# A change to a kernel

A Trainium2 kernel in raw Bass. Each change is traced through the code before it is run; then its result is given, and at the end why.

## The inputs

From the reference program:

~~~python
D_MODEL = 1024
BATCH = 1
SEQ = 128
DEPTH = 2
DEC_BATCH = 1
DEC_SEQ = 512
PAST_LEN = 128
GRID_W = 64
NORM_EPS = 1e-6
D_FF = 4 * D_MODEL
N_EVEN = (DEPTH + 1) // 2
N_ODD = DEPTH // 2
HEAD_DIM = 64
A_HEADS = 8
A_KV_HEADS = 2
A_WIDTH = A_HEADS * HEAD_DIM
A_KV_WIDTH = A_KV_HEADS * HEAD_DIM
Q_BLOCK = 128
ROPE_THETA = 10000.0
ATTN_SCALE = HEAD_DIM ** -0.5
B_HEADS = 8
B_DK = 64
B_DV = 64
B_FDIM = B_HEADS * B_DK
B_VDIM = B_HEADS * B_DV
B_CHUNK = 64
AB_SIZES = (A_WIDTH, A_KV_WIDTH, A_KV_WIDTH, B_FDIM, B_FDIM, B_FDIM, B_VDIM, B_VDIM)
AB_IN = A_WIDTH + 2 * A_KV_WIDTH + 3 * B_FDIM + 2 * B_VDIM
AB_OUT = A_WIDTH + B_VDIM
C_N = 64
C_HEADS = D_MODEL // C_N
DECAY_LORA = 64
AAA_LORA = 64
GATE_LORA = 128
LN_X_EPS = 64e-5
kernel_name = 'hybrid_dit_gqa_hgrn2_rwkv7_step'
~~~

The reference program's inputs, by name, type and shape:

~~~text
x_prompt: float32 [1, 128, 1024]
x_sample: float32 [1, 512, 1024]
cache_attn_k: float32 [1, 1, 128, 2, 64]
cache_attn_v: float32 [1, 1, 128, 2, 64]
state_hgrn_fwd: float32 [1, 1, 8, 64, 64]
state_hgrn_bwd: float32 [1, 1, 8, 64, 64]
state_rwkv_fwd: float32 [1, 1, 16, 64, 64]
state_rwkv_bwd: float32 [1, 1, 16, 64, 64]
c: float32 [1, 1024]
c_ctx: float32 [1024]
ada_w: float32 [2, 1024, 6144]
ada_b: float32 [2, 6144]
norm1_w: float32 [2, 1024]
norm2_w: float32 [2, 1024]
ab_w_in: float32 [1, 1024, 3328]
ab_w_out: float32 [1, 1024, 1024]
attn_q_norm: float32 [1, 64]
attn_k_norm: float32 [1, 64]
hgrn_lb: float32 [2, 512]
hgrn_g_norm: float32 [1, 64]
rwkv_mix: float32 [1, 6, 1024]
rwkv_wr: float32 [1, 1024, 1024]
rwkv_wk: float32 [1, 1024, 1024]
rwkv_wv: float32 [1, 1024, 1024]
rwkv_wo: float32 [1, 1024, 1024]
rwkv_w0: float32 [1, 2, 1024]
rwkv_w1: float32 [1, 2, 1024, 64]
rwkv_w2: float32 [1, 2, 64, 1024]
rwkv_a0: float32 [1, 2, 1024]
rwkv_a1: float32 [1, 2, 1024, 64]
rwkv_a2: float32 [1, 2, 64, 1024]
rwkv_g1: float32 [1, 1024, 128]
rwkv_g2: float32 [1, 128, 1024]
rwkv_k_k: float32 [1, 1024]
rwkv_k_a: float32 [1, 1024]
rwkv_r_k: float32 [1, 16, 64]
rwkv_ln_w: float32 [1, 1024]
rwkv_ln_b: float32 [1, 1024]
mlp_w1: float32 [2, 1024, 4096]
mlp_w2: float32 [2, 4096, 1024]
~~~

## The kernel

This version passes the check below. Parts that the changes do not touch are left out, as marked.

~~~python
from contextlib import ExitStack
import numpy as np
import concourse.bass as bass
from concourse import mybir
F32 = mybir.dt.float32
F32R = mybir.dt.float32r
ALU = mybir.AluOpType
ACT = mybir.ActivationFunctionType
AXX = mybir.AxisListType.X
P = 128
D = 1024
KT = D // P
NS, NP_ = 512, 128
T = NS + NP_
# ... lines 15 to 26 left out
C_ID, C_MEAN, C_BD64, C_ROPE, C_RWKV, C_HGRN, C_SEL, C_DIAG, C_OFF, C_I64, C_SCAN, C_END = (
    0, 128, 256, 384, 512, 768, 1024, 1026, 1282, 1346, 1410, 1410 + T + 1)
def constants():
# ... lines 30 to 32 left out
    c[:, C_MEAN:C_MEAN + P] = 1.0 / D
# ... lines 34 to 56 left out
    both = np.stack([np.cos(ang), np.sin(ang)]).astype(np.float32)
    both = np.repeat(both, 2, axis=2)
    both = np.concatenate([both, both], axis=2)
# ... lines 60 to 63 left out
U_X, U_H = 0, 8
# ... lines 65 to 72 left out
HGROUPS = 4
WB = 2048
HN = T // 2
# ... lines 76 to 78 left out
M_HL = M_HH + 4 * 7 * HN
M_SUM = M_HL + 4 * 8 * HN
# ... lines 81 to 84 left out
def program(nc, a, o):
    with ExitStack() as ctx:
# ... lines 87 to 92 left out
        PC = sb("param_cols", [P, 3, P])
        ADAS = sb("ada", [P, LAYERS, 48, 2])
        SC = sb("silu_c", [P, 2, KT])[:, :, :]
        SCW = sb("silu_c_rows", [P, KT, 32])[:, :, :]
# ... lines 97 to 99 left out
        EPSC = sb("eps_cols", [P, 4])
        NGATE = sb("negative_gate", [P, KT, 2])[:, :, :]
        PS = ctx.enter_context(nc.psum_tensor("psum", [P, 8, 512], F32))
        sems = {}
        def S(name):
            if name not in sems:
                sems[name] = ctx.enter_context(nc.semaphore(name))
            return sems[name]
        def unit(u, n=1):
            return AR[:, u * T:(u + n) * T] if n == 1 else AR[:, u * T:(u + n) * T].rearrange("p (u t) -> p u t", u=n)
        def flat(off, n):
            return AR[:, off:off + n]
        def pair(b, n=T):
            return PS[:, b:b + 2, :].rearrange("p b n -> p (b n)")[:, 0:n]
        def con(c, n=P):
            return CON[:, c:c + n]
        ident = con(C_ID)
        bd64 = con(C_BD64)
        GROUPS = ((0, NS), (NS, NP_))
# ... lines 119 to 123 left out
        def mm(out, lhsT, rhs, start=True, stop=True, shared=False):
            return nc.tensor.matmul(out, lhsT, rhs, start=start, stop=stop, skip_group_check=shared)
# ... lines 126 to 132 left out
        V, A, G = nc.vector, nc.scalar, nc.gpsimd
        def log_exp_tables():
            A.preload_act_table_set("natural_log_exp_and_others")
        def cols(w, c0, n):
            return w[:, c0:c0 + n].rearrange("(k p) n -> p k n", p=P)
# ... lines 138 to 191 left out
        def load_blocks(sp, name, after=lambda i: None, skip=0):
            for i, (w, kt, n, _) in enumerate(stages[name]):
                if i < skip:
                    continue
# ... lines 196 to 206 left out
                after(i)
# ... lines 208 to 217 left out
        def products(pe, name, act, each=None, after=lambda n: None):
            n = first_tile[name]
            for i, (_, kt, cn, tiles) in enumerate(stages[name]):
# ... lines 221 to 223 left out
                for kind, j, _x in tiles:
# ... lines 225 to 227 left out
                    for k in range(kt):
# ... lines 229 to 231 left out
                        if n in fast_of:
# ... lines 233 to 240 left out
                            last = mm(PS[:, pb + 1, 0:NP_], w[:, k, 128 * j:128 * j + 128], act(i, k)[:, NS:T], **se)
                        elif kind == "cm":
                            lw = w[:, k, 128 * j:128 * j + 128]
                            mm(PS[:, pb, 0:NS], lw, act(i, k)[:, 0:NS], **se)
                            last = mm(PS[:, pb + 1, 0:NP_], lw, act(i, k)[:, NS:T], **se)
                        elif kind == "tm":
                            last = mm(PS[:, pb, 0:cn], act(i, k)[:, 128 * _x:128 * _x + 128], w[:, k, :], **se)
                        else:
                            last = mm(PS[:, pb, 0:128], act(i, k)[:, 128 * _x:128 * _x + 128], w[:, k, 128:256], **se)
                    last.then_inc(S("tile_product"), 1)
                    after(n)
# ... lines 252 to 293 left out
                return PROJ_W[q % 2], PROJ_W[2 if q % 2 == 0 else 3 + half],                     lambda k: PROJ_H[half][:, k, 0:NS], lambda k: PROJ_L[half][:, k, 0:NS], x0
            w = OUT_W[int(name[-1])]
            l = int(name[-1])
            return w[q % 2], w[2 + q % 2], lambda k: OUT_H[l][k], lambda k: OUT_L[l][k], x0
        def fast_raw(f):
            n, i, j = fast_n[f]
            name = next(x for x in FAST if first_tile[x] <= n < first_tile[x] + sum(len(b[3]) for b in stages[x]))
            b = first_block[name] + i
            return name, n, b, slot(b, KT, stages[name][i][2])[:, :, 128 * j:128 * j + 128]
        def fast_high(act, f):
            name, n, b, raw = fast_raw(f)
            act.wait_ge(loaded(b), loaded_at[b])
            if f - fast_first[name] >= 2:
                act.wait_ge(S("tile_product"), fast_n[f - 2][0] + 1)
            A.activation(fast_operands(name, n)[0], raw, ACT.Copy).then_inc(S("fast_high"), 1)
        def fast_low(dve, f):
            name, n, _b, raw = fast_raw(f)
            w = fast_operands(name, n)
            dve.wait_ge(S("fast_high"), f + 1)
            V.tensor_tensor(w[1], raw, w[0], ALU.subtract).then_inc(S("fast_low"), 1)
        def tile_at(name, n):
            return next(t for m, _i, t in tile_list(name) if m == n)
        AROW = flat(U_S * T, 1024).rearrange("p (s n) -> p s n", s=2)
        def late(l, b):
            return l == 1 or b >= ADA_FIRST
        LATE = [(0, b) for b in range(ADA_FIRST, 12)] + [(1, b) for b in range(12)]
        AROWS = [AROW, flat((U_S + 12) * T, 1024).rearrange("p (s n) -> p s n", s=2)]
        def ada_bank(l, b):
            return 4 if late(l, b) else 6 + b % 2
        def ada_rows_pe(pe, l, b):
            i = first_block["ada1"] + LATE.index((l, b)) if late(l, b) else first_block["ada0"] + b
            pe.wait_ge(loaded(i), loaded_at[i])
            w = slot(i, 8, 512)
            if late(l, b):
                pe.wait_ge(S("ada_cols"), 12 * l + b)
            elif b >= 2:
                pe.wait_ge(S("ada_cols"), b - 1)
            for k in range(KT):
                st = 32 * (k % 4)
                last = mm(PS[st:st + 32, ada_bank(l, b), :], SCW[:, k, :], w[:, k, :], start=k < 4, stop=k >= 4)
            last.then_inc(S("tile_product"), 1)
        def ada_turn_pe(pe, l, b):
            pe.wait_ge(S("ada_rows"), 12 * l + b + 1)
            for j in range(4):
                ins = nc.tensor.transpose(PS[:, ada_bank(l, b), 128 * j:128 * j + 128],
                                          AROWS[late(l, b)][:, b % 2, 128 * j:128 * j + 128], ident)
            ins.then_inc(S("ada_turned"), 1)
        def ada_act(act, l, b):
            act.wait_ge(S("tile_product"), (first_tile["ada1"] + LATE.index((l, b)) if late(l, b) else first_tile["ada0"] + b) + 1)
            if b >= 2:
                act.wait_ge(S("ada_turned"), 12 * l + b - 1)
            A.activation(AROWS[late(l, b)][:, b % 2, :], PS[:, ada_bank(l, b), :], ACT.Copy).then_inc(S("ada_rows"), 1)
        def ada_cols(dve, l, b):
            dve.wait_ge(S("ada_turned"), 12 * l + b + 1)
            parts = PS[:, ada_bank(l, b), :].rearrange("p (m q x) -> p m x q", m=4, q=4)[:, :, 0:2, :]
            V.tensor_reduce(ADAS[:, l, 4 * b:4 * b + 4, :], parts, AXX, ALU.add).then_inc(S("ada_cols"), 1)
        def ada_pe(pe, l):
            pe.wait_ge(S("silu_rows"), 1)
            for b in range(ADA_FIRST):
                ada_rows_pe(pe, l, b)
                if b == 1:
                    norm_pe(pe, 0)
                if b:
                    ada_turn_pe(pe, l, b - 1)
            ada_turn_pe(pe, l, ADA_FIRST - 1)
        def ada_dve(dve, step, l, b0, b1):
            ADA = ADAS[:, l, :, :]
            dve.wait_ge(S("ada_cols"), 12 * l + b1)
            m = slice(4 * b0, 4 * b1)
            bias = PC[:, 0, R_ADAB + 48 * l + 4 * b0:R_ADAB + 48 * l + 4 * b1]
            for g in range(2):
                step(V.tensor_tensor(ADA[:, m, g], ADA[:, m, g], bias, ALU.add))
            for w, (row, q) in enumerate(((R_N1, 8), (R_N2, 32))):
                if not 4 * b0 <= q < 4 * b1:
                    continue
                for g in range(2):
                    step(V.scalar_tensor_tensor(GAIN[:, 2 * l + w, :, g], ADA[:, q:q + 8, g], 1.0,
                                                PC[:, 0, row + 8 * l:row + 8 * l + 8], ALU.add, ALU.mult))
# ... lines 372 to 382 stand in the diff
                pool.wait_ge(S("norm_square"), 8 * i + k + 1)
# ... lines 384 to 394 stand in the diff
            sh = 0 if w == 0 else 24
            for k in range(KT):
                act.wait_ge(S("norm_scaled"), 8 * i + k + 1)
                if w == 1 and k >= 2:
                    act.wait_ge(S("norm_split"), 8 * (i // 2) + k - 1)
                for g, (t0, n) in enumerate(GROUPS):
                    dst = (NTMP[:, k % 2, :] if w else H[:, k, :])[:, t0:t0 + n]
                    ins = A.activation(dst, unit(U_S + 3 + k % 2)[:, t0:t0 + n], ACT.Identity,
                                       scale=GAIN[:, i, k, g:g + 1], bias=ADAS[:, i // 2, sh + k, g:g + 1])
                ins.then_inc(S("norm_out"), 1)
                if i == 2 and k:
                    scale_act(act, 0, k - 1)
        def norm_pe(pe, i):
            pe.wait_ge(S("norm_squares_added"), 6 * i + 6)
# ... lines 409 to 416 stand in the diff
            for k in which:
                dve.wait_ge(S("norm_rms"), i + 1)
                if k >= 2:
                    dve.wait_ge(S("norm_out"), 8 * i + k - 1)
                V.tensor_tensor(unit(U_S + 3 + k % 2), X[:, k, :], unit(U_S + 2), ALU.mult).then_inc(S("norm_scaled"), 1)
        def norm_dve(dve, i):
            if i == 0:
                norm_scale(dve, i, range(2, KT))
                return
# ... lines 426 to 436 stand in the diff
            if i == 1 and k == 0:
                for q in range(2):
                    dve.wait_ge(S(f"hgrn_final_out{q}"), 2 * 32)
            split(dve, "norm_high", "norm_split", NTMP[:, k % 2, :], NH[:, k, :], NL[:, k, :])
        NH = in_arena("norm_high", M_NH, [P, KT, T], F32R)[:, :, :]
        NL = in_arena("norm_low", M_NL, [P, KT, T], F32R)[:, :, :]
        NTMP = in_arena("norm_whole", M_HH, [P, 2, T])[:, :, :]
        HBH = in_arena("hidden_high", M_HH, [P, 4, 7, HN], F32R)[:, :, :, :]
        HRAW = in_arena("hidden", M_HL, [P, 4, 8, HN])[:, :, :, :]
        HBL = in_arena("hidden_low", M_HL, [P, 4, 8, HN], F32R)[:, :, :, :]
        WRAW = in_arena("weights", M_RAW, [P, 2, WB])[:, :, :]
        WHI = in_arena("weights_high", M_WH, [P, 2, WB], F32R)[:, :, :]
        WLO = in_arena("weights_low", M_WL, [P, 2, WB], F32R)[:, :, :]
        SUMS = in_arena("weight_sums", M_SUM, [P, 4, 4, P])[:, :, :, :]
        W0H, W0L = (in_arena(f"first_{x}", M_W0 + 1024 * q, [P, KT, P], F32R)[:, :, :] for q, x in enumerate(("high", "low")))
        def block_of(w, kt):
            return w.rearrange("p (k n) -> p k n", k=kt)
        BLOCKS = [(grp, kind, b) for grp in range(HGROUPS) for kind in ("up", "down") for b in range(4)]
        NBLK = len(BLOCKS)
        UPS, TILES = 4 * HGROUPS, 8 * HGROUPS
        FIRST_STEPS = [(0, 0), (0, 1)] + [s for k in range(KT - 2) for s in ((1, k), (0, k + 2))] + [(1, KT - 2), (1, KT - 1)]
        split_n = {}
        H_B11, H_B12, H_B21, H_B22, H_T1, H_T3, H_T2, H_T4 = range(8)
        W_A11, W_S1, W_S2, W_A12, W_S3, W_S4, W_A22 = range(7)
        S_OF = {W_S3: 0, W_S1: 1, W_S2: 2, W_S4: 3}
        R_OF = {W_A11: 0, W_A12: 2, W_A22: 3}
        Q_OF = {1: (W_A11, H_B11), 5: (W_S1, H_T1), 6: (W_S2, H_T2), 2: (W_A12, H_B21), 7: (W_S3, H_T3), 3: (W_S4, H_B22), 4: (W_A22, H_T4)}
        WALK = [(0, q, 0, 3) for q in (1, 5, 2, 3)] + [(0, q, 3, 4) for q in (1, 2)]
        WALK += [(0, 6, 0, 4), (0, 5, 3, 4), (0, 3, 3, 4), (0, 7, 0, 4), (1, 1, 0, 4), (0, 4, 0, 4)]
        for i in (1, 2):
            WALK += [(i, q, 0, 4) for q in (5, 6, 2, 7, 3)] + [(i + 1, 1, 0, 4), (i, 4, 0, 4)]
        WALK += [(3, q, 0, 4) for q in (5, 6, 2, 7, 3, 4)]
        DONE = [(i, q) for i, q, _k0, k1 in WALK if k1 == 4]
        PREPARED = [(0, j) for j in range(7)] + [(i + 1, Q_OF[q][0]) for i, q in DONE if i < 3]
        SUMS_DONE = [max(n for n, (i, j) in enumerate(PREPARED) if i == d and j in S_OF) + 1 for d in range(4)]
        def group_n(l, grp):
            return HGROUPS * l + grp
        def done_n(l, grp, i, q):
            return 28 * group_n(l, grp) + DONE.index((i, q)) + 1
        def prepared_n(l, grp, i, j):
            return 28 * group_n(l, grp) + PREPARED.index((i, j)) + 1
        def bank_of(i, q):
            if i == 0 and q == 3:
                return 3
            return 4 * (i % 2) + {1: 0, 6: 0, 7: 0, 4: 0, 5: 1, 3: 1, 2: 2}[q]
        def tiles_of(x, g):
            return x[:, g % 2, :].rearrange("p (j k n) -> p j k n", j=2, k=KT)
        def slots_of(x):
            return x.rearrange("p s (j k n) -> p (s j) k n", j=4, k=4)
        def quarters(g):
            return WRAW[:, g % 2, :].rearrange("p (k r n) -> p r k n", k=4, r=4)
        def split(dve, high_sem, low_sem, x, high, low):
            split_n[high_sem] = split_n.get(high_sem, 0) + 1
            V.tensor_copy(high, x).then_inc(S(high_sem), 1)
            dve.wait_ge(S(high_sem), split_n[high_sem])
            V.tensor_tensor(low, x, high, ALU.subtract).then_inc(S(low_sem), 1)
        def mlp_sp(sp, l):
            for n, (grp, kind, b) in enumerate(BLOCKS):
                g = NBLK * l + n
                if n >= 2:
                    before, what, i = BLOCKS[n - 2]
                    if what == "up":
                        sp.wait_ge(S("mlp_weights_low"), UPS * l + 4 * before + i + 1)
                    else:
                        sp.wait_ge(S("slot_low"), 28 * group_n(l, before) + max(x for x, (d, _j) in enumerate(PREPARED) if d == i) + 1)
                if kind == "up":
                    c = 1024 * grp + 256 * b
                    src = a["mlp_w1"][l][:, c:c + 256]
                else:
                    src = a["mlp_w2"][l][1024 * grp:1024 * grp + 1024, 256 * b:256 * b + 256]
                sp.dma_start(WRAW[:, g % 2, :].rearrange("p (k n) -> p k n", k=KT), src.rearrange("(k p) n -> p k n", p=P))\
                    .then_inc(S(f"mlp_loaded{g % 2}"), 16)
        def wait_loaded(eng, g):
            eng.wait_ge(S(f"mlp_loaded{g % 2}"), 16 * (g // 2 + 1))
        def mlp_pe(pe, l):
            def up(grp, b):
                g = NBLK * l + 8 * grp + b
                wh, wl = (tiles_of(x, g) for x in (WHI, WLO))
                if grp == 0 and b == 0:
                    pe.wait_ge(S("first_low"), l + 1)
                    for j, k in FIRST_STEPS:
                        if j == 0:
                            pe.wait_ge(S("norm_split"), KT * l + k + 1)
# ... lines 520 to 522 left out
                        for term, (w, x) in enumerate(((high, NH), (high, NL), (low, NH))):
                            for g2 in range(2):
                                ins = mm(PS[:, 2 * j + g2, 0:HN], w, x[:, k, HN * g2:HN * g2 + HN],
# ... lines 526 to 530 left out
                for j in range(2):
# ... lines 532 to 534 left out
                    else:
                        pe.wait_ge(S("down_evacuated"), done_n(l, grp - 1, 2, 4))
                    for k in range(KT):
                        for term, (w, x) in enumerate(((wh, NH), (wh, NL), (wl, NH))):
                            for g2 in range(2):
                                ins = mm(PS[:, 2 * j + g2, 0:HN], w[:, j, k, :], x[:, k, HN * g2:HN * g2 + HN],
                                         start=k == 0 and term == 0, stop=k == KT - 1 and term == 2)
                    ins.then_inc(S("up_product"), 1)
            def down(grp):
                h = 16 * group_n(l, grp)
                for i, q, k0, k1 in WALK:
                    slot_, o = Q_OF[q]
                    bank = bank_of(i, q)
                    if k0 == 0:
                        pe.wait_ge(S("slot_low"), prepared_n(l, grp, i, slot_))
                        if q in (6, 7, 4):
                            pe.wait_ge(S("down_evacuated"), done_n(l, grp, i, {6: 1, 7: 6, 4: 7}[q]))
                        elif q == 3 and i:
                            pe.wait_ge(S("down_evacuated"), done_n(l, grp, i, 5))
                        elif i == 0:
                            pe.wait_ge(S("up_evacuated"), TILES * l + 8 * grp + (7 if q in (1, 5) else 8))
                        elif i >= 2:
                            pe.wait_ge(S("down_evacuated"), done_n(l, grp, i - 2, 4))
                        elif group_n(l, grp):
                            pe.wait_ge(S("down_evacuated"), 28 * group_n(l, grp))
                    if i == 0:
                        last = {H_B11: 1, H_B21: 2, H_B22: 2, H_T1: 3, H_T3: 3, H_T2: 4, H_T4: 4}[o]
                        pe.wait_ge(S("hidden_split"), h + 12 + (last if k1 == 4 else 0))
                    wh, wl = (slots_of(x)[:, slot_] for x in (WHI, WLO))
                    for k in range(k0, k1):
                        xh, xl = HBH[:, k, o - (o > H_B12), :], HBL[:, k, o, :]
                        for term, (w, x) in enumerate(((wh, xh), (wh, xl), (wl, xh))):
                            ins = mm(PS[:, bank, 0:HN], w[:, k, :], x, start=k == 0 and term == 0 and (q in (1, 5, 2) or bank == 3),
# ... lines 568 to 570 left out
            for grp in range(HGROUPS):
# ... lines 572 to 576 left out
        def up_high(act, l, grp, b):
# ... lines 578 to 581 left out
            elif grp:
                act.wait_ge(S("down_product"), done_n(l, grp - 1, 3, (2, 4)[b]))
# ... lines 584 to 594 left out
        def slot_high(act, l, grp, i, j):
            wait_loaded(act, NBLK * l + 8 * grp + 4 + i)
            if i:
                q = next(q for q, (x, _o) in Q_OF.items() if x == j)
                act.wait_ge(S("down_product"), done_n(l, grp, i - 1, q))
            else:
                act.wait_ge(S("up_product"), TILES * l + 8 * grp + (6 if j < 4 else 7 if j < 6 else 8))
            if j in S_OF:
                act.wait_ge(S("weight_sums"), 3 * (4 * group_n(l, grp) + i) + {W_S3: 1, W_S1: 1, W_S2: 2, W_S4: 3}[j])
            A.activation(slots_of(WHI)[:, j], slot_raw(l, grp, i, j), ACT.Copy).then_inc(S("slot_high"), 1)
        def slot_low(dve, l, grp, i, j):
            dve.wait_ge(S("slot_high"), prepared_n(l, grp, i, j))
            V.tensor_tensor(slots_of(WLO)[:, j], slot_raw(l, grp, i, j), slots_of(WHI)[:, j], ALU.subtract)\
                .then_inc(S("slot_low"), 1)
        def weight_sums(dve, l, grp, i, part):
            g, n = NBLK * l + 8 * grp + 4 + i, 3 * (4 * group_n(l, grp) + i)
            w = quarters(g)
            if part == 0:
                wait_loaded(dve, g)
                if n:
                    dve.wait_ge(S("slot_low"), 28 * group_n(l, grp - (i == 0)) + SUMS_DONE[i - 1])
                V.tensor_tensor(SUMS[:, 0:2], w[:, 0:4:3], w[:, 1:2].broadcast_to([P, 2, 4, P]), ALU.add)\
                    .then_inc(S("weight_sums"), 1)
            else:
                dve.wait_ge(S("weight_sums"), n + part)
                V.tensor_tensor(SUMS[:, 1 + part], SUMS[:, part], w[:, (0, 2)[part - 1]], ALU.add).then_inc(S("weight_sums"), 1)
        def mlp_first_block(dve, l):
            g = NBLK * l
            wait_loaded(dve, g)
            raw = block_of(WRAW[:, g % 2, :], KT)[:, :, 0:P]
            V.tensor_copy(W0H, raw).then_inc(S("first_high"), 1)
            dve.wait_ge(S("first_high"), l + 1)
            V.tensor_tensor(W0L, raw, W0H, ALU.subtract).then_inc(S("first_low"), 1)
        def second_tile_high(act, l):
            g = NBLK * l
            raw, high = raw_tiles(g)[:, :, 1, :], tiles_of(WHI, g)[:, 1]
            A.activation(high, raw, ACT.Copy).then_inc(S("mlp_weights_high"), 1)
        def second_tile_low(dve, l):
            g = NBLK * l
            raw, high, low = raw_tiles(g)[:, :, 1, :], tiles_of(WHI, g)[:, 1], tiles_of(WLO, g)[:, 1]
            dve.wait_ge(S("mlp_weights_high"), UPS * l + 1)
            V.tensor_tensor(low, raw, high, ALU.subtract).then_inc(S("mlp_weights_low"), 1)
        def mlp_act(act, step, l):
            def hidden(grp, b, j):
                t = 8 * grp + 2 * b + j
                act.wait_ge(S("up_product"), TILES * l + t + 1)
                h = HRAW[:, b, 2 * j:2 * j + 2, :]
                A.activation(h, PS[:, 2 * j:2 * j + 2, 0:HN], ACT.Relu).then_inc(S("up_evacuated"), 1)
                act.wait_ge(S("up_evacuated"), TILES * l + t + 1)
                A.activation(h, h, ACT.Square).then_inc(S("hidden_raw"), 1)
                act.wait_ge(S("hidden_raw"), TILES * l + t + 1)
                if j == 0:
                    A.activation(HBH[:, b, 0, :], HRAW[:, b, H_B11, :], ACT.Copy).then_inc(S("hidden_high"), 1)
                else:
                    A.activation(HBH[:, b, 1:3, :], HRAW[:, b, H_B21:H_B22 + 1, :], ACT.Copy).then_inc(S("hidden_high"), 1)
            def sums_high(grp, b, part):
                act.wait_ge(S("hidden_sums"), 2 * (4 * group_n(l, grp) + b) + part + 1)
                A.activation(HBH[:, b, 3 + 2 * part:5 + 2 * part, :], HRAW[:, b, 4 + 2 * part:6 + 2 * part, :], ACT.Copy)\
                    .then_inc(S("hidden_high"), 1)
            for grp in range(HGROUPS):
                for b in range(4):
                    if b < 3:
                        up_high(act, l, grp, b + 1)
                    else:
                        for j in range(4):
                            slot_high(act, l, grp, 0, j)
                    hidden(grp, b, 0)
                    if b == 3:
                        slot_high(act, l, grp, 0, W_S3)
                        slot_high(act, l, grp, 0, W_S4)
                    hidden(grp, b, 1)
                    for part in range(2):
                        sums_high(grp, b, part)
                slot_high(act, l, grp, 0, W_A22)
                for i, q in DONE:
                    if i < 3:
                        slot_high(act, l, grp, i + 1, Q_OF[q][0])
                    elif q == 2 and grp + 1 < HGROUPS:
                        up_high(act, l, grp + 1, 0)
                    if l == 0 and grp + 1 == HGROUPS and i and q == 5:
# ... lines 675 to 682 stand in the diff
            V.tensor_scalar(NGATE, ADAS[:, l, 40:48, :], -1.0, None, ALU.mult).then_inc(S("negative_gate"), 1)
            dve.wait_ge(S("negative_gate"), l + 1)
            def hidden(grp, b):
                h, n = HRAW[:, b], 4 * group_n(l, grp) + b
                dve.wait_ge(S("hidden_raw"), TILES * l + 8 * grp + 2 * b + 2)
                V.tensor_tensor(h[:, H_T1:H_T3 + 1, :], h[:, H_B11:H_B22 + 1:3, :], h[:, H_B12:H_B12 + 1, :].broadcast_to([P, 2, HN]), ALU.subtract)\
                    .then_inc(S("hidden_sums"), 1)
                dve.wait_ge(S("hidden_sums"), 2 * n + 1)
                dve.wait_ge(S("hidden_high"), 4 * n + 1)
                V.tensor_tensor(HBL[:, b, H_B11, :], h[:, H_B11, :], HBH[:, b, 0, :], ALU.subtract).then_inc(S("hidden_split"), 1)
                step(V.scalar_tensor_tensor(h[:, H_T2, :], h[:, H_T1, :], -1.0, h[:, H_B22, :], ALU.mult, ALU.subtract))
                V.scalar_tensor_tensor(h[:, H_T4, :], h[:, H_T2, :], -1.0, h[:, H_B21, :], ALU.mult, ALU.subtract).then_inc(S("hidden_sums"), 1)
                dve.wait_ge(S("hidden_sums"), 2 * n + 2)
                dve.wait_ge(S("hidden_high"), 4 * n + 2)
                V.tensor_tensor(HBL[:, b, H_B21:H_B22 + 1, :], h[:, H_B21:H_B22 + 1, :], HBH[:, b, 1:3, :], ALU.subtract).then_inc(S("hidden_split"), 1)
                for part in range(2):
                    if b == 3 and part:
                        evacuate(grp, 0, 1)
                    dve.wait_ge(S("hidden_high"), 4 * n + 3 + part)
                    o = slice(4 + 2 * part, 6 + 2 * part)
                    V.tensor_tensor(HBL[:, b, o, :], h[:, o, :], HBH[:, b, 3 + 2 * part:5 + 2 * part, :], ALU.subtract).then_inc(S("hidden_split"), 1)
            def add(i, row, half, bank):
                m = 2 * i + row
                gate = NGATE if row else ADAS[:, l, 40:48, :]
                for g, t0, t1 in ((0, 0, HN),) if half == 0 else ((0, HN, NS), (1, NS, T)):
                    x, c = X[:, m, t0:t1], t0 - HN * half
                    ins = V.scalar_tensor_tensor(x, PS[:, bank, c:c + t1 - t0], gate[:, m, g:g + 1], x, ALU.mult, ALU.add)
                return ins
            def evacuate(grp, i, q):
                n = done_n(l, grp, i, q)
                dve.wait_ge(S("down_product"), n)
                if n > 1:
                    dve.wait_ge(S("down_evacuated"), n - 1)
                bank = bank_of(i, q)
                if i == 0 and q == 5:
                    add(i, 0, 1, bank)
                row, half = {1: (0, 0), 2: (0, 0), 6: (0, 1), 3: (0, 1), 5: (1, 1), 7: (1, 1), 4: (1, 0)}[q]
                add(i, row, half, bank).then_inc(S("down_evacuated"), 1)
            for grp in range(HGROUPS):
                for b in range(4):
                    if b < 3:
                        up_low(dve, l, grp, b + 1)
                    else:
                        for part in range(3):
                            weight_sums(dve, l, grp, 0, part)
                        for j in range(6):
                            slot_low(dve, l, grp, 0, j)
                    hidden(grp, b)
                for i, q in DONE:
                    if (i, q) != (0, 1):
                        evacuate(grp, i, q)
                    else:
                        slot_low(dve, l, grp, 0, W_A22)
                    if i < 3:
                        if q == 1:
                            weight_sums(dve, l, grp, i + 1, 0)
                        elif q in (5, 2) and DONE.index((i, q)) == 7 * i + 1:
                            weight_sums(dve, l, grp, i + 1, 1)
                            weight_sums(dve, l, grp, i + 1, 2)
                        slot_low(dve, l, grp, i + 1, Q_OF[q][0])
                    elif q == 7 and grp + 1 < HGROUPS:
                        up_low(dve, l, grp + 1, 0)
        def in_dve(dve, step):
            H = unit(U_H, 8)
            for k in range(KT):
                dve.wait_ge(S("norm_out"), k + 1)
                step(V.tensor_copy(IN_T[:, k % 2, :], H[:, k, 0:NS]))
                V.tensor_tensor(IN_L[:, k, :], H[:, k, 0:NS], IN_T[:, k % 2, :], ALU.subtract).then_inc(S("in_split"), 1)
            f0 = fast_first["in"]
            fast_low(dve, f0)
            dve.wait_ge(S("in_split"), KT)
            dve.wait_ge(S("tile_product"), fast_n[f0][0])
            for k in range(KT):
                V.tensor_copy(IN_H[:, k, 0:NS], H[:, k, 0:NS]).then_inc(S("fast_x"), 1)
            n0 = first_tile["in"]
            fast_low(dve, f0 + 1)
            for n in range(n0 + 11, n0 + 31):
                i, x = n - n0, tile_at("in", n)[2]
                if i < 30:
# ... lines 762 to 770 left out
                elif i >= 23:
                    dve.wait_ge(S("gate_sigmoid"), i - 22)
                    V.tensor_tensor(unit(x), pair(2 * (n % 2)), unit(U_S + n % 2), ALU.mult).then_inc(S("tile_evacuated"), 1)
        def out_x(name, k):
            return unit((U_MIX if name == "out0" else U_R) + k)[:, 0:NS]
        def residual_dve(dve, name, gate):
            ADA = ADAS[:, int(name[-1]), :, :]
            X = unit(U_X, 8)
# ... lines 779 to 795 left out
        def out_splits_act(act, step, name):
# ... lines 797 to 802 left out
            for k in range(KT):
                if k < 6:
                    fast_high(act, f0 + 2 + k)
                norm_square(act, i, k, "tile_evacuated", first_tile[name] + k + 1)
            norm_rms(act, step, i)
        def evac_act(act, name, func, tm_dst, after=lambda n: None, gated=lambda x: False):
            first_gated = first_tile["in"] + 23
            for n, i, (kind, j, x) in tile_list(name):
                act.wait_ge(S("tile_product"), n + 1)
                pb = 2 * (n % 2)
                if gated(x) and kind == "cm":
                    if n - first_gated >= 2:
                        act.wait_ge(S("tile_evacuated"), n - 1)
                    A.activation(unit(U_S + n % 2), pair(pb), ACT.Sigmoid).then_inc(S("gate_sigmoid"), 1)
                    if n + 2 in fast_of and fast_raw(fast_of[n + 2])[0] == name:
                        fast_high(act, fast_of[n + 2])
                    continue
                if kind == "cm":
                    ins = A.activation(unit(x), pair(pb), func(x))
# ... lines 822 to 827 left out
                after(n)
# ... lines 829 to 838 left out
        def qk_act(act, step, n):
            i = n - first_tile["in"]
            if 10 <= i < 15:
# ... lines 842 to 845 left out
                A.activation(unit(U_S + k % 2), unit(U_Q + QK_TILES[k]), ACT.Square).then_inc(S("qk_square"), 1)
            if i == 11:
                log_exp_tables()
            if 11 <= i < 16:
# ... lines 850 to 854 left out
                step(A.activation(r, pair(4), ACT.Ln, bias=EPSC[:, 0:1]))
# ... lines 856 to 868 left out
        def qk_pe(pe, n):
            i = n - first_tile["in"]
            if 11 <= i < 16:
# ... lines 872 to 877 left out
                mm(PS[:, 5, 0:NP_], bd64, sq[:, NS:T]).then_inc(S("qk_sum"), 1)
            if 13 <= i < 18:
# ... lines 880 to 883 left out
                mm(PS[:, 6, 0:NS], con(C_ROPE), unit(U_Q + QK_TILES[k])[:, 0:NS]).then_inc(S("qk_swapped"), 1)
# ... lines 885 to 908 left out
        HALF = [slice(0, 64), slice(64, 128)]
# ... lines 910 to 913 left out
        def attn_pe(pe):
            def scores(m):
# ... lines 916 to 918 left out
                for c0, n, b in ((0, NS, 0), (NS, NP_, 1)) if t < 4 else ((T, NP_, 0),):
                    for h, r in enumerate(HALF):
                        ins = mm(PS[:, 2 * h + b, 0:n], unit(U_Q + hp)[r, 128 * t:128 * t + 128], KD[r, hp // 2, c0:c0 + n])
# ... lines 922 to 954 left out
        def attn_dve(dve, step):
            def row_max(m):
                k = keys_of(ATT[m][1])
                dve.wait_ge(S("att_scores"), m + 1)
                for h in range(2):
                    st = att_small(m, h)
                    step(V.tensor_reduce(st[:, 0:1], pair(2 * h, k), AXX, ALU.max))
# ... lines 962 to 982 left out
        def attn_act(act):
            def exps(m):
# ... lines 985 to 987 left out
                for h in range(2):
                    st = att_small(m, h)
                    act.wait_ge(S("att_max"), 2 * m + h + 1)
                    A.activation(PR[m % 2][:, h, 0:k], pair(2 * h, k), ACT.Exp, scale=ATTN_SCALE, bias=st[:, 1:2],
# ... lines 992 to 1033 left out
        def hgrn_pe(pe):
# ... lines 1035 to 1092 left out
            def norm(p):
# ... lines 1094 to 1096 left out
                mm(PS[:, 7, 0:NP_], bd64, ON[:, 1, NS:T]).then_inc(S("hgrn_o_sum"), 1)
# ... lines 1098 to 1121 left out
        def hgrn_dve(dve, step):
# ... lines 1123 to 1143 left out
            def mask(m):
# ... lines 1145 to 1147 left out
                for d in range(2):
                    ins = V.tensor_tensor(HGM[:, m % 2, d, :, :], PS[:, 0:2, 128 * d:128 * d + 128],
                                          con(C_HGRN + 128 * d).unsqueeze(1).broadcast_to([P, 2, 128]), ALU.mult)
                ins.then_inc(S("hgrn_masked"), 1)
            def states(m):
# ... lines 1153 to 1160 left out
                for x in range(2):
                    if 2 * i + x == 7:
                        continue
# ... lines 1164 to 1208 left out
        def hgrn_act(act, step):
            act.wait_ge(S("kv_stored"), 32)
            def logs(p):
                if p:
                    act.wait_ge(S("hgrn_staged"), 2 * p)
                for d in range(2):
                    A.activation(HT[:, d, :], h_key(p, d), ACT.Ln).then_inc(S("hgrn_log"), 1)
# ... lines 1216 to 1233 left out
            def square(p):
                act.wait_ge(S("hgrn_o"), p + 1)
                A.activation(ON[:, 1, :], ON[:, 0, :], ACT.Square).then_inc(S("hgrn_o_square"), 1)
            def rms(p):
                act.wait_ge(S("hgrn_o_sum"), p + 1)
                step(A.activation(ON[:, 1, :], pair(6), ACT.Ln, bias=EPSC[:, 0:1]))
# ... lines 1240 to 1428 left out
        def run_iteration(n, order, tasks, side=None, aux={}):
            for entry in order:
# ... lines 1431 to 1433 left out
                if not first <= m < NB:
                    continue
# ... lines 1436 to 1462 left out
        def rwkv_pe(pe):
            before = [None]
            def wide(lhsT, rhs):
                mm(PS[:, 6, 0:NS], lhsT, rhs[:, 0:NS])
                return mm(PS[:, 7, 0:NP_], lhsT, rhs[:, NS:T])
# ... lines 1468 to 1472 left out
            def lora(w, c0, t0, n):
                for d, r in enumerate(HALF):
                    for h in range(2):
                        ins = mm(PS[HALF[h], 6 + d, c0:c0 + n], LW[r, w, 64 * h:64 * h + 64], MID[r, w, t0:t0 + n])
                return ins
            def side(item):
# ... lines 1479 to 1482 left out
                if kind in LORA:
                    pe.wait_ge(S("rwkv_weights"), 64 * (q + 1))
                    if kind == "prompt":
                        lora(0, 0, NS, NP_)
                        lora(1, NP_, NS, NP_).then_inc(S("rwkv_lora"), 1)
# ... lines 1488 to 1515 left out
                elif kind == "values":
                    for t in range(TT_):
                        ins = nc.tensor.transpose(pair(6)[:, 128 * t:128 * t + 128], RV[:, t, 128 * q:128 * q + 128], ident)
                    ins.then_inc(S("rwkv_values_psum"), 1)
            def to_token(bank, c0, lhsT, rhs):
                for hh, d, h in ALL8:
                    ins = mm(PS[HALF[d], bank + h, c0 + 64 * hh:c0 + 64 * hh + 64], lhsT[HALF[h], d, hh, :], rhs[HALF[h], d, hh, :])
                return ins
            def to_home(bank, c0, lhsT, rhs):
                for hh, d, h in ALL8:
                    ins = mm(PS[HALF[h], bank + d, c0 + 64 * hh:c0 + 64 * hh + 64], lhsT[HALF[d], h, hh, :], rhs[HALF[d], h, hh, :])
                return ins
            def on_token(bank, lhsT, rhs):
                for hh, h, d in ALL8:
                    c0 = 128 * h + 64 * hh
                    ins = mm(PS[HALF[d], bank, c0:c0 + 64], lhsT[HALF[d], h, hh, :], rhs[HALF[d], h, hh, :])
                return ins
            def from_keys(m, c0, lhsT, rhs):
                for hh, d, h, c in units_of(m):
                    ins = mm(PS[HALF[d], h, c0 + 64 * hh:c0 + 64 * hh + 64], lhsT(d, c, HALF[h]), rhs(d, c, HALF[h]))
# ... lines 1536 to 1577 left out
            def off_diagonal(m):
# ... lines 1579 to 1581 left out
                for hh, h, d in ALL8:
                    c0 = 128 * h + 64 * hh
                    last = mm(PS[HALF[d], 2, c0:c0 + 64], QO[m % 2][HALF[d], h, 0, hh, :], DD[HALF[d], h, 1, hh, :])
                    c0 = 128 * step_of(d, hh) + 64 * h
                    ins = mm(PS[HALF[d], 3, c0:c0 + 64], KB[m % 2][HALF[1 - d], h, d, hh, 0:64], UV[m % 2][HALF[1 - d], step_of(d, hh), 2 * d + h, :])
                last.then_inc(S("b_product"), 1)
# ... lines 1588 to 1652 left out
        def rwkv_act(act, step):
# ... lines 1654 to 1658 left out
            def side(item):
                kind, q = item
                if kind in LORA:
# ... lines 1662 to 1666 left out
                    for w in range(2) if kind == "prompt" else ("wa".index(kind),):
                        for d in range(2):
                            col = (R_W0, R_A0)[w] + 8 * d + q
                            bias = PC[:, 1, col:col + 1]
                            if kind == "prompt":
                                ins = A.activation((SW, AD)[w][d][:, NS:T], PS[:, 6 + d, NP_ * w:NP_ * w + NP_], ACT.Sigmoid, bias=bias)
                            else:
                                ins = A.activation((SW, AD)[w][d][:, 0:NS], PS[:, 6 + d, :], ACT.Sigmoid, bias=bias)
                    ins.then_inc(S("rwkv_sig"), 1)
                elif kind == "k_sum":
                    log_exp()
                    act.wait_ge(S("rwkv_k_max"), q + 1)
                    step(A.activation(RT, RT, ACT.Ln, scale=64.0 * LN_LIFT))
                    A.activation(RT, RT, ACT.Exp, scale=-0.5, bias=EPSC[:, 2:3]).then_inc(S("rwkv_k_rs"), 1)
# ... lines 1681 to 1690 left out
                elif kind == "mean":
                    act.wait_ge(S("rwkv_centred"), q + 1)
                    A.activation(SQ2, K[:, q, :], ACT.Square).then_inc(S("rwkv_yc_square"), 1)
                elif kind == "bonus":
                    act.wait_ge(S("rwkv_bonus_psum"), q + 1)
                    A.activation(BN[q % 2], pair(6), ACT.Copy, scale=64.0).then_inc(S("rwkv_bonus"), 1)
                elif kind == "var":
                    log_exp()
                    act.wait_ge(S("rwkv_var"), q + 1)
                    step(A.activation(RT2, pair(6), ACT.Ln, bias=EPSC[:, 1:2]))
                    A.activation(RT2, RT2, ACT.Exp, scale=-0.5).then_inc(S("rwkv_y_rs"), 1)
            def k_square(q):
                if q:
                    act.wait_ge(S("rwkv_staged"), 5 * q)
                A.activation(SQ, K[:, q, :], ACT.Square, scale=PC[:, 1, R_KK + q:R_KK + q + 1]).then_inc(S("rwkv_k_square"), 1)
# ... lines 1706 to 1764 left out
        def rwkv_dve(dve, step):
            i64 = con(C_I64, 64).unsqueeze(1).unsqueeze(1).broadcast_to([P, 2, 2, 64])
# ... lines 1767 to 1775 left out
            def k_max(q):
                dve.wait_ge(S("rwkv_k_sum"), q + 1)
                V.tensor_scalar(RT, pair(6), 1e-24 / 64, None, ALU.max).then_inc(S("rwkv_k_max"), 1)
# ... lines 1779 to 1802 left out
            def pairs_of(bank, c0, n):
                return PS[:, bank:bank + 2, c0:c0 + 2 * n].rearrange("p d (h x) -> p d h x", h=2)
            both = CON[:, C_RWKV:C_RWKV + 256].rearrange("p (d x) -> p d x", d=2)
            off = con(C_OFF, 64).unsqueeze(1).unsqueeze(1).broadcast_to([P, 2, 2, 64])
            def gram(m):
                dve.wait_ge(S("a_product"), 4 * m + A_PR["Q"])
                V.tensor_tensor(QD.rearrange("p d w h x -> p d (w h x)"), PS[:, 0:2, 0:256],
                                con(C_DIAG, 256).unsqueeze(1).broadcast_to([P, 2, 256]), ALU.mult).then_inc(S("a_vector"), 1)
# ... lines 1811 to 1846 left out
            def side(item):
# ... lines 1848 to 1850 left out
                elif kind == "mean":
                    dve.wait_ge(S("rwkv_mean"), q + 1)
                    V.tensor_tensor(K[:, q, :], YS, pair(6), ALU.subtract).then_inc(S("rwkv_centred"), 1)
                elif kind == "gate":
                    dve.wait_ge(S("rwkv_gate"), q + 1)
                    V.tensor_tensor(R[:, q, :], K[:, q, :], pair(6), ALU.mult).then_inc(S("rwkv_pair_done"), 1)
                elif kind == "values":
                    dve.wait_ge(S("rwkv_bonus"), q + 1)
                    dve.wait_ge(S("rwkv_values_psum"), q + 1)
                    V.tensor_tensor(BN[q % 2], BN[q % 2], pair(6), ALU.mult).then_inc(S("rwkv_bonus_v"), 1)
# ... lines 1861 to 1898 left out
        def rwkv_pool(pool, step):
            def units(x):
                return con(C_I64, 64)[x].unsqueeze(1).broadcast_to([x.stop - x.start, 2, 64])
            i64 = con(C_I64, 64).unsqueeze(1).unsqueeze(1).broadcast_to([P, 2, 2, 64])
# ... lines 1903 to 1921 left out
            def plus_one(m, sem, count, out, x):
                G.tensor_tensor(out, x, i64, ALU.add).then_inc(S(sem), 1)
                pool.wait_ge(S(sem), count)
# ... lines 1925 to 1980 left out
        def load_input(sp):
            sp.dma_start(con(0, C_END), a["constants"]).then_inc(S("const_loaded"), 16)
# ... lines 1983 to 2005 left out
        def setup_pe(pe):
            def turn(k):
# ... lines 2008 to 2010 left out
                for t in range(TT_):
                    ins = nc.tensor.transpose(pair(b)[:, 128 * t:128 * t + 128], XROWS[:, t, 128 * k:128 * k + 128], ident)
# ... lines 2013 to 2023 left out
        def setup_act(act, step):
            for k in range(KT):
# ... lines 2026 to 2033 left out
                A.activation(unit(U_X + k), pair(2 * (k % 2)), ACT.Copy).then_inc(S("x_in"), 1)
                if k:
                    norm_square(act, 0, k - 1, "x_in", k)
            norm_square(act, 0, KT - 1, "x_in", KT)
        def setup_dve(dve, step):
            step(V.memset(EPSC[:, 0:1], EPS))
            step(V.memset(EPSC[:, 1:2], LN_X_EPS))
            step(V.memset(EPSC[:, 2:3], LN_LIFT_BACK))
# ... lines 2042 to 2058 left out
        def out_pe(pe):
            for t in range(TT_):
                for b in range(2):
# ... lines 2062 to 2064 left out
                    for k in range(4):
                        ins = nc.tensor.transpose(PS[:, b, 128 * k:128 * k + 128],
                                                  unit(U_X + 4 * b + k)[:, 128 * t:128 * t + 128], ident)
# ... lines 2068 to 2110 left out
        def _(pe):
# ... lines 2112 to 2114 left out
            products(pe, "in", act_h, each=lambda i, k: pe.wait_ge(S("norm_out"), k + 1), after=lambda n: qk_pe(pe, n))
# ... lines 2116 to 2138 left out
        def _(dve):
# ... lines 2140 to 2143 left out
            norm_scale(dve, 0, range(2))
# ... lines 2145 to 2254 left out
~~~

## The check

Each version is built for the chip and then run in the instruction-level simulator with its race detector on. The run must end, and the outputs must be finite and agree with the reference within bounds. A version can fail by a data race, a semaphore race, a deadlock, NaN or inf, wrong values, a read of memory that it has not written, or a refusal by the build. The simulator fills memory that was never written with NaN and refuses most reads of bytes that still belong to an earlier tile. The race detector takes semaphore waits and drains, with what follows from them, as order. Queue order serves between TensorE's matmuls and transposes, except in the row-tile case below; on another engine it does not order a compute instruction's write after an earlier compute instruction's read, whatever the distance. It also counts as data races, when nothing orders them, two engines on one PSUM bank and 32-partition quadrant, reads included; two matmuls from different row tiles of one tiling mode into one bank and quadrant; and two Pool instructions in which different Q7 cores both read or both write the same 16 partitions, the cores being counted from each operand's start partition. A wait on an engine's compute instruction covers its earlier compute instructions. Most reads of SBUF or PSUM bytes last written under another tensor's name are refused, padding included.

## Change 1, to the kernel above

~~~diff
--- before.py
+++ after.py
@@ -372,11 +372,17 @@
             V.memset(SML[:, 20:21], 0.0).then_inc(S("tile_evacuated"), b1 - b0)
         norms = [0]
         NORM_AT = [(24, 25, 26), (U_S, U_S + 1, U_S + 5), (16, 17, 18), (U_S, U_S + 1, U_S + 5)]
-        def norm_square(act, i, k, ready, count):
+        def norm_square(act, i, k, ready, count, first_half=None):
             act.wait_ge(S(ready), count)
             if k >= 2:
                 act.wait_ge(S("norm_squares_added"), 6 * i + max(1, k - 2))
-            A.activation(unit(NORM_AT[i][k % 2]), unit(U_X + k), ACT.Square).then_inc(S("norm_square"), 1)
+            to, x = unit(NORM_AT[i][k % 2]), unit(U_X + k)
+            if first_half:
+                c0, after = first_half
+                A.activation(to[:, c0:T], x[:, c0:T], ACT.Square)
+                act.wait_ge(S(ready), after)
+                to, x = to[:, 0:c0], x[:, 0:c0]
+            A.activation(to, x, ACT.Square).then_inc(S("norm_square"), 1)
         def norm_pool(pool, i):
             a0, a1, total = (unit(u) for u in NORM_AT[i])
             for k in range(1, KT - 1):
@@ -384,11 +390,13 @@
                 if k > 1:
                     pool.wait_ge(S("norm_squares_added"), 6 * i + k - 1)
                 G.tensor_tensor(total, a0 if k == 1 else total, (a0, a1)[k % 2], ALU.add).then_inc(S("norm_squares_added"), 1)
+        def mean_bank(i):
+            return 2 if i == 2 else 4
         def norm_rms(act, step, i):
             log_exp_tables()
             act.wait_ge(S("norm_sum"), i + 1)
             r = unit(U_S + 2)
-            step(A.activation(r, pair(4), ACT.Ln, bias=EPSC[:, 0:1]))
+            step(A.activation(r, pair(mean_bank(i)), ACT.Ln, bias=EPSC[:, 0:1]))
             A.activation(r, r, ACT.Exp, scale=-0.5).then_inc(S("norm_rms"), 1)
         def norm_act(act, step, i, w):
             H = unit(U_H, 8)
@@ -409,8 +417,9 @@
             for x, last in ((unit(NORM_AT[i][2]), False), (unit(NORM_AT[i][1]), True)):
                 if last:
                     pe.wait_ge(S("norm_square"), 8 * i + 8)
-                mm(PS[:, 4, 0:NS], con(C_MEAN), x[:, 0:NS], start=not last, stop=last)
-                ins = mm(PS[:, 5, 0:NP_], con(C_MEAN), x[:, NS:T], start=not last, stop=last)
+                b = mean_bank(i)
+                mm(PS[:, b, 0:NS], con(C_MEAN), x[:, 0:NS], start=not last, stop=last)
+                ins = mm(PS[:, b + 1, 0:NP_], con(C_MEAN), x[:, NS:T], start=not last, stop=last)
             ins.then_inc(S("norm_sum"), 1)
         def norm_scale(dve, i, which):
             X = unit(U_X, 8)
@@ -426,11 +435,12 @@
             norm_scale(dve, i, range(2))
             for k in range(KT):
                 if i == 2:
+                    norm_scale(dve, i, range(k + 2, min(k + 3, KT)))
                     mix_dve(dve, None, 0, k)
-                else:
-                    norm_split(dve, i, k)
-                    if k == 0:
-                        second_tile_low(dve, i // 2)
+                    continue
+                norm_split(dve, i, k)
+                if k == 0:
+                    second_tile_low(dve, i // 2)
                 norm_scale(dve, i, range(k + 2, min(k + 3, KT)))
         def norm_split(dve, i, k):
             dve.wait_ge(S("norm_out"), 8 * i + k + 1)
@@ -675,8 +685,9 @@
                         for k in (2 * i - 2, 2 * i - 1):
                             norm_square(act, 2, k, "down_evacuated", done_n(l, grp, i - 1, 4))
             if l == 0:
-                for k in (KT - 2, KT - 1):
-                    norm_square(act, 2, k, "down_evacuated", 28 * HGROUPS)
+                last = HGROUPS - 1
+                norm_square(act, 2, KT - 2, "down_evacuated", done_n(l, last, 3, 3))
+                norm_square(act, 2, KT - 1, "down_evacuated", done_n(l, last, 3, 7), (HN, done_n(l, last, 3, 4)))
                 norm_rms(act, step, 2)
         def mlp_dve(dve, step, l):
             X = unit(U_X, 8)
~~~

### Trace

1. Hunks in order.
- `norm_square` gains `first_half`, splitting one Square into columns `c0:T`, then `0:c0`, with a wait between. It touches units 16/17, X and `norm_square`.
- `mean_bank(i)` is new: 2 for norm 2, else 4. `norm_rms` reads `pair(mean_bank(i))`.
- `norm_pe` writes banks b and b+1.
- `norm_dve` for i == 2 puts `norm_scale(k + 2)` before `mix_dve(k)`; the other norms go on below a `continue`.
- `mlp_act`, l == 0: square 6 waits done_n(0,3,3,3). Square 7 waits done_n(0,3,3,7) for columns 320 on, then done_n(0,3,3,4) for the rest.

2. Order of the last evacuations. The tail of WALK gives (2,3), (3,1), (2,4), (3,5), (3,6), (3,2), (3,7), (3,3), (3,4). DONE has 28 entries, since each (i,q) closes once with k1 == 4. For group 3 of layer 0, done_n is 84 + index + 1: (3,7) is 110, (3,3) is 111 and (3,4) is 112. The old constant 28*HGROUPS was 112. The semaphore has one producer, DVE, and `evacuate` waits n-1 before working, so value n means all evacuations to n are complete.

3. Is X[:,6] final at 111? For i = 3, m = 6 + row. Row 0 is touched by q1 (half 0), q6 (half 1), q2 (half 0) and q3 (half 1). The last is q3, number 111. The extra add applies only to `i == 0 and q == 5`. Square 6 therefore reads final data, and no later `add` writes row 6.

4. Is X[:,7] columns 320:640 final at 110? Row 1 is touched by q5 (half 1), q7 (half 1) and q4 (half 0). Half 1 covers `(0, HN, NS), (1, NS, T)`, that is 320:512 and 512:640, last written by q7 = 110. Half 0 is 0:320, written by q4 = 112 alone. With c0 = HN = 320 the upper Square reads 320:640 while DVE may write 0:320: disjoint bytes. The lower Square waits 112. The dividing column and the counts agree. An off-by-one on the three-instruction-free path is excluded too: the increment sits on the last instruction of `add`, which covers the earlier one.

5. The upper Square carries no increment. Does the consumer see it? `norm_pe` waits `norm_square` 8*2+8 = 24, set by the lower Square, a later ACT instruction; a wait on a compute instruction covers its engine's earlier compute instructions. Total increments stay at eight per norm, so `norm_pool` (13+k values, k to 6) is unaffected. The two Squares write disjoint columns.

6. Destination reuse. Square 7 writes unit 17 (k % 2 = 1). Its earlier reader is Pool k = 5, the fifth increment, value 12+5 = 17. The wait is 12 + max(1,5) = 17 and precedes both halves. Square 6 writes unit 16, last read by Pool k = 4, value 16, and waits 12+4 = 16. Closed. Pool k = 6 then waits norm_square 19+... exactly 16+6+1 = 23.

7. Could writing units 16/17 earlier overwrite operands of product (3,4)? Squares 0 and 1 go to the same two units at (1,5), when HBH and HBL are already complete and still awaited by products of i = 2 and 3. An overlap would already spoil those, so these bytes are not the hidden operands. The weight slots are rewritten by later `slot_high` calls up to the i = 3 slots, and squares 2 to 5 fall among those and their reads; a shared byte would show as corruption. The offsets themselves are left out.

8. Step 5 miswrote a range: Pool waits 16 + k + 1, so for k = 1 to 6 these are 18 to 23; all are met by squares 1 to 6.

9. Banks. The first mean matmul now needs only norm_squares_added 18, hence square 6, hence evacuation 111. DVE may still be reading bank_of(3,4) = 4 for evacuation 112. Would the mean matmul collide? It goes to bank 2 (and 3 for the prompt group), not to 4. Bank 5, last used by q3, is not involved either. Under the old banks this earlier start would collide; the bank move removes it.

10. Who last used banks 2 and 3? Up products use 2*j+g2 = 0 to 3, read by ACT Relu, earlier on ACT than square 6. Bank 3 takes (0,3), evacuated by DVE. Bank 2 takes (0,2) and (2,2), also evacuated before 111. Products of i = 1 and 3 use 4, 5 and 6; i = 2 q5/q3 use 1. All those reads lie behind 111, which reaches PE through ACT and Pool. PE's own earlier writes are ordered by its queue: the contraction spans all 128 rows, so no differing row tiles. `start=not last` clears each bank at the first mean matmul and the second accumulates, banks 2 and 3 separately.

11. Who touches banks 2 and 3 next? `norm_rms` reads pair(2), 512+128 columns, exactly what was written, after norm_sum 3. The following `products` use 2*(n % 2), so bank 2 is a candidate. Their activations come from mixes, which need norm_out, norm_scaled and then `dve.wait_ge(S("norm_rms"), i + 1)`. That increment is on the Exp, after the stepped Ln. So the overwrite is ordered after the Ln read. Late ada work uses bank 4 only. The lines starting the next phase are left out.

12. Reordering for i = 2. DVE now runs scale0, scale1, scale2, mix0, scale3, mix1, scale4, ..., scale7, mix5, mix6, mix7. ACT runs out0, out1, scale_act0, out2, scale_act1, ... Is there a cycle? scale2 waits norm_out 17, from out0, which needs only scale0. scale4 waits norm_out 19, from out2, which follows scale_act0; mix0 is already issued before scale3. Generally scale(k+2) needs out(k), behind scale_act(k-2), while mix(k-2) and mix(k-1) precede it on DVE. The last, scale7 (k = 5), needs out5 behind scale_act3; mix3 and mix4 are done. No cycle unless scale_act(k-2) needs mix(k), which its index does not suggest.

13. Bytes in that reordering: scale(k+2) writes unit U_S+3+k%2, last read by out(k), guarded by norm_out 8i+k+1. Whether `mix_dve` borrows that unit as scratch is in left-out lines. X and U_S+2 are only read. For i = 1 and 3 the else body is the same sequence after the `continue`. k = 6 and 7 give empty ranges.

14. Operands and names: ACT slices SBUF and Ln reads two PSUM banks in fp32 as before; `last` in `mlp_act` is a plain local integer. No growth in space.

15. Weighing: the riskiest new access is the mean matmul issued while DVE still reads bank 4. It is closed by `return 2 if i == 2 else 4` with the wait on 111. Split squares, counts and reorder hold. Remaining doubt lies in the unseen `mix_dve`, `scale_act` and the start of the next phase. The forecast is that the version will pass.

Verdict before the run: it passes the check (chance of passing: 87 in 100).

### Result

The version passed the check. It also gave the right result on a Trainium2 chip.

## Why change 1 passed

A near version failed with a data race:

~~~text
PsumBankConflict: PSUM bank conflict (core 0): PE WRITE(psum) and the earlier DVE READ(psum) both use PSUM bank 4, partitions 0-31, and nothing orders them: the earlier instruction is DVE instruction #1020 and engine PE is only synchronized with DVE instructions through #1019.
[cut]
~~~

From that version to this one:

~~~diff
--- before.py
+++ after.py
@@ -391,9 +391,11 @@
                     pool.wait_ge(S("norm_squares_added"), 6 * i + k - 1)
                 G.tensor_tensor(total, a0 if k == 1 else total, (a0, a1)[k % 2], ALU.add).then_inc(S("norm_squares_added"), 1)
+        def mean_bank(i):
+            return 2 if i == 2 else 4
         def norm_rms(act, step, i):
             log_exp_tables()
             act.wait_ge(S("norm_sum"), i + 1)
             r = unit(U_S + 2)
-            step(A.activation(r, pair(4), ACT.Ln, bias=EPSC[:, 0:1]))
+            step(A.activation(r, pair(mean_bank(i)), ACT.Ln, bias=EPSC[:, 0:1]))
             A.activation(r, r, ACT.Exp, scale=-0.5).then_inc(S("norm_rms"), 1)
         def norm_act(act, step, i, w):
@@ -416,6 +418,7 @@
                 if last:
                     pe.wait_ge(S("norm_square"), 8 * i + 8)
-                mm(PS[:, 4, 0:NS], con(C_MEAN), x[:, 0:NS], start=not last, stop=last)
-                ins = mm(PS[:, 5, 0:NP_], con(C_MEAN), x[:, NS:T], start=not last, stop=last)
+                b = mean_bank(i)
+                mm(PS[:, b, 0:NS], con(C_MEAN), x[:, 0:NS], start=not last, stop=last)
+                ins = mm(PS[:, b + 1, 0:NP_], con(C_MEAN), x[:, NS:T], start=not last, stop=last)
             ins.then_inc(S("norm_sum"), 1)
         def norm_scale(dve, i, which):
~~~

The riskiest place is the first mean matmul of norm 2. `norm_pe` starts it on `norm_squares_added` 18, which needs square 6. That square now waits only for `done_n(l, last, 3, 3)` = 111, where it used to wait for 112. Evacuation 112, of product (3, 4), may still be reading `bank_of(3, 4)` = 4.

`return 2 if i == 2 else 4` keeps the matmul off that bank. Banks 2 and 3 were last read by the Relu activations and by evacuations before 111. The Ln reads the same pair through `pair(mean_bank(i))`.

The near version wrote banks 4 and 5. Its message names a PE write and DVE instruction #1020 on bank 4, with PE synchronized through #1019. Likely #1020 is the single `add` of evacuation 112, and #1019 is the last instruction of evacuation 111. The kernel before the change also used bank 4, but both last squares waited for 112 there.

The deciding rule is that two engines may not use one PSUM bank and quadrant unordered. The Trainium skill's PSUM page states it, and the message applies it.

The split square holds too. Columns 320 to 639 of row 7 are final at 110 and columns 0 to 319 at 112. The increment sits on the second half.

The trace in hindsight. The forecast was right, and step 9 decided it, with step 10 clearing banks 2 and 3. The near run confirms step 9's claim that the old banks would collide.

Step 5 is false in "13+k values": Pool waits `8 * i + k + 1` = 17+k, so 18 to 23, as step 8 then states. Step 6's fragment "19+..." is likewise false; the value is the 23 it ends on.

Step 7 closes the overlap with hidden operands and weight slots by inference from the passing kernel, since the offsets are left out. Steps 11 to 13 rest on left-out lines: the start of the next phase, `scale_act` and `mix_dve`. The pass settles these doubts for the simulator, and the correct chip result agrees.

To carry over. When a wait before a matmul is lowered to an earlier evacuation count, list the evacuations no longer covered and compare the PSUM banks they read with the banks the matmul writes.
